# A change to a kernel

A Trainium2 kernel in raw Bass for eight cores. Each change is traced through the code before it is run; then its result is given, and at the end why.

## The inputs

From the reference program:

~~~python
D_MODEL = 1024
BATCH = 8
SEQ = 2048
DEPTH = 1
DEC_BATCH = 128
DEC_SEQ = 8
N_MEM = 256
D_A = 384
D_B = 384
N_XHEADS = 4
XHEAD_DIM = 64
D_X = N_XHEADS * XHEAD_DIM
D_MIX = D_A + D_B + D_X
CONV_A = 3
CONV_B = 31
SPLIT_SIZES = (D_A, D_A, D_A, D_A, D_B, D_B, D_B, D_X, D_X)
D_IN = 4 * D_A + 3 * D_B + 2 * D_X
EPS = 1e-6
def setup_inputs(seed: int = 0) -> dict:
    key = jax.random.key(seed)
    ks = jax.random.split(key, 24)
    f32 = jnp.float32
    nrm = lambda k, shape, s: jax.random.normal(k, shape, f32) * s
    return {
        "x_prompt": nrm(ks[0], (BATCH, SEQ, D_MODEL), 1.0),
        "x_sample": nrm(ks[1], (DEC_BATCH, DEC_SEQ, D_MODEL), 1.0),
        "state_conv_a": nrm(ks[2], (DEPTH, DEC_BATCH, CONV_A - 1, D_A), 1.0),
        "state_conv_b": nrm(ks[3], (DEPTH, DEC_BATCH, CONV_B - 1, D_B), 0.5),
        "cache_mem_k": nrm(ks[4], (DEPTH, DEC_BATCH, N_MEM, N_XHEADS, XHEAD_DIM), 1.0),
        "cache_mem_v": nrm(ks[5], (DEPTH, DEC_BATCH, N_MEM, N_XHEADS, XHEAD_DIM), 1.0),
        "mem_prompt": nrm(ks[6], (BATCH, N_MEM, D_MODEL), 1.0),
        "g_norm": 1.0 + nrm(ks[7], (DEPTH, D_MODEL), 0.02),
        "w_in": nrm(ks[8], (DEPTH, D_MODEL, D_IN), D_MODEL ** -0.5),
        "w_conv_a": nrm(ks[9], (DEPTH, CONV_A, D_A), CONV_A ** -0.5),
        "b_conv_a": nrm(ks[10], (DEPTH, D_A), 0.01),
        "w_conv_b": nrm(ks[11], (DEPTH, CONV_B, D_B), CONV_B ** -0.5),
        "b_conv_b": nrm(ks[12], (DEPTH, D_B), 0.01),
        "ln_g": 1.0 + nrm(ks[13], (DEPTH, D_B), 0.02),
        "ln_b": nrm(ks[14], (DEPTH, D_B), 0.01),
        "w_out": nrm(ks[15], (DEPTH, D_MIX, D_MODEL), D_MIX ** -0.5),
        "g_mem": 1.0 + nrm(ks[16], (DEPTH, D_MODEL), 0.02),
        "w_mem_k": nrm(ks[17], (DEPTH, D_MODEL, D_X), D_MODEL ** -0.5),
        "w_mem_v": nrm(ks[18], (DEPTH, D_MODEL, D_X), D_MODEL ** -0.5),
        "g_final": 1.0 + nrm(ks[19], (D_MODEL,), 0.02),
    }
~~~

## The kernel

This version passes the check below. Parts that the changes do not touch are left out, as marked.

~~~python
import numpy as np
import concourse.bass as bass
import concourse.mybir as mybir
from concourse.bass_utils import run_bass_kernel_spmd
from contextlib import ExitStack
F32 = mybir.dt.float32
BF16 = mybir.dt.bfloat16
AF = mybir.ActivationFunctionType
ALU = mybir.AluOpType
AXX = mybir.AxisListType.X
EPS = 1e-6
NCORES = 8
# ... lines 13 to 24 left out
S = "s"
OUT = [(b, t) for b in (0, 1, 2) for t in range(4)] + [(S, 0)] + [(3, t) for t in range(4)]
NO = {k: i for i, k in enumerate(OUT)}
# ... lines 28 to 60 left out
    def wait_ge(self, sem, n):
        if n > self.seen.get(sem.name, 0):
            self.seen[sem.name] = n
            self.engine.wait_ge(sem, n)
def build_nc():
# ... lines 66 to 84 left out
    yp = dout("yp", (2048, 1024))
    ys = dout("ys", (128, 1024))
# ... lines 87 to 97 left out
    with ExitStack() as es:
# ... lines 99 to 174 left out
        v_xh, v_ht, v_resid, v_norm, v_win, v_mem = sem("x_scaled"), sem("h_copy"), sem("resid"), sem("y_norm"), sem("w_cast_dve"), sem("mem_v")
# ... lines 176 to 185 left out
        d_y = [sem("dma_y%d" % i) for i in range(4)]
# ... lines 187 to 197 left out
        def x_res(k):
            n = NO[k]
            return stg[:, n % 4, :], d_res[n % 4], 16 * (n // 4 + 1)
# ... lines 201 to 215 left out
        def bank_read(k):
# ... lines 217 to 247 left out
            if s == "out":
                return v_resid, 2 * NO[k[1:3]] + k[3] + 1
# ... lines 250 to 279 left out
        def tensor_program(pe):
# ... lines 281 to 357 left out
            def out_proj(b, tiles):
                o = outT_s if b == S else outT
                for grp in (tiles,):
                    banks = {(t, half): free_bank(on, "out", b, t, half) for t in grp for half in range(2)}
                    on.wait_ge(d_wout, 16)
                    for ks in ((0, 1, 6, 7), (2, 3, 4, 5)):
                        for t in grp:
                            for half in range(2):
                                for k in ks:
                                    if b == S:
# ... lines 368 to 458 left out
            for b in range(4):
# ... lines 460 to 471 left out
                if b == 3:
                    out_proj(S, (0,))
# ... lines 474 to 544 left out
        def scalar_program(act):
# ... lines 546 to 626 left out
            def conv_out(b, j):
# ... lines 628 to 637 left out
                if j == 2 and b:
                    on.wait_ge(c_sq2, NO[b - 1, 3] + 1)
# ... lines 640 to 646 left out
            def out_square(b, t):
                n = NO[b, t]
# ... lines 649 to 653 left out
                if b != S:
                    on.wait_ge(*full("lnst", b))
                act.activation(out=yq[2], in_=x_res((b, t))[0], func=AF.Square, accum_out=ss2[:, n % 4:n % 4 + 1]).then_inc(c_sq2, 1)
# ... lines 657 to 721 left out
            for b in range(4):
# ... lines 723 to 728 left out
                if b == 3:
                    out_square(S, 0)
# ... lines 731 to 775 left out
        def vector_program(dve):
# ... lines 777 to 788 left out
            def copy_h(kind, b, t):
# ... lines 790 to 796 left out
                if kind == "s":
                    dst = hT_s[:]
                else:
                    dst = hT[b % 2][:, :, t * 128:(t + 1) * 128]
                    if b >= 2:
                        on.wait_ge(*full("bg", b - 2, 2))
                dve.tensor_tensor(out=dst, in0=src, in1=cst[:, C_GN:C_GN + 8].unsqueeze(2).to_broadcast([128, 8, 128]), op=ALU.mult).then_inc(v_ht, 1)
# ... lines 804 to 904 left out
            def out_norm(b, t):
                n = NO[b, t]
                x = x_res((b, t))[0]
                on.wait_ge(d_gfin, 16)
                on.wait_ge(g_rs2, n + 1)
                for h in LAST_HALVES if (b, t) == (3, 3) else (slice(0, 1024),):
                    dve.scalar_tensor_tensor(out=x[:, h], in0=x[:, h], scalar=rs2[:, n % 4:n % 4 + 1], in1=gfin[:, h], op0=ALU.mult,
                                             op1=ALU.mult).then_inc(v_norm, 1)
            def out_resid(b, t):
                x, s, v = x_res((b, t))
# ... lines 915 to 1001 left out
            for b in range(4):
# ... lines 1003 to 1010 left out
                if b == 3:
                    out_resid(S, 0)
                    out_norm(S, 0)
# ... lines 1014 to 1073 left out
                    copy_h(*nxt[1])
                    scale_x(*nxt[3])
                for jx in range(2):
                    attn_out(b, jx)
                on.wait_ge(g_lnr, b + 1)
                ln_nb(lnt, v_lnnb)
                conv_a(b, 1)
                if g0 is not None:
                    score_max_s(g0 + 1)
                ln_elem(b)
                if nxt:
                    copy_h(*nxt[2])
                for k in nxt[4:]:
                    scale_x(*k)
                if g0 is not None:
                    norm_p_s(g0 + 1)
                out_b(b, 0)
                conv_a(b, 2)
                out_b(b, 1)
                out_b(b, 2)
                for k in nxt[3:]:
                    copy_h(*k)
                if b == 0:
                    glu_s()
                for t in range(4):
                    out_resid(b, t)
                    if t:
                        out_norm(b, t - 1)
                    if g0 is not None and t == 2:
                        turned_p_s(g0 + 1)
                out_norm(b, 3)
                if g0 is not None:
                    mask_o_s(g0 + 1)
                if b == 0:
                    conv_a_s()
        def pool_program(pool):
            on = Waits(pool)
            own = [0]
            def rsqrt(dst, src, mul, n_src, done):
                pool.tensor_scalar(out=dst, in0=src, scalar1=mul, scalar2=EPS, op0=ALU.mult, op1=ALU.add).then_inc(g_self, 1)
                own[0] += 1
                on.wait_ge(g_self, own[0])
                pool.tensor_tensor(out=dst, in0=dst, in1=nhalf[:, 0:n_src], op=ALU.pow).then_inc(done, 1)
            def rsqrt_x(kind, b, t):
                n = NP[kind, b, t]
                on.wait_ge(c_ssq, n + 1)
                if n >= 8:
                    on.wait_ge(v_xh, n - 7)
                rsqrt(rsn[:, n % 8:n % 8 + 1], ssn[:, n % 8:n % 8 + 1], 1.0 / 1024, 1, g_rsn)
            def u_out(b):
                for j in range(3):
                    if b == S:
                        on.wait_ge(v_s, DVE_S["glu"])
                        pool.dma_start(out=uds_v[:, j, :], in_=ubuf_s[:, j, :]).then_inc(d_uw[j], 16)
                    else:
                        on.wait_ge(v_glu, by3(b, j))
                        pool.dma_start(out=ud_v[:, j, 30 + 512 * b:30 + 512 * b + 512], in_=ubuf[:, j, :]).then_inc(d_uw[j], 16)
            def u_in(b):
                n = {0: 1, S: 2, 1: 3, 2: 4, 3: 5}[b]
                if b == S:
                    on.wait_ge(*full("out", 0, 3, 1))
                elif b:
                    on.wait_ge(*full("out", b - 1, 3, 1))
                if b == 1:
                    on.wait_ge(*full("s_conv"))
                for j in range(3):
                    on.wait_ge(d_uw[j], 16 * n)
                    for t in range(4):
                        q = slice(32 * t, 32 * t + 32)
                        if b == S:
                            src = uds[128 * j:128 * j + 128, t:t + 608].rearrange("(g c) w -> c g w", c=32)
                            pool.dma_start(out=u4_s[q, j, :, 0:608], in_=src).then_inc(d_u4[j], 16)
                        else:
                            w = 540 - (t == 3)
                            src = ud[128 * j:128 * j + 128, 512 * b + t:512 * b + t + w].rearrange("(g c) w -> c g w", c=32)
                            pool.dma_start(out=u4[q, j, :, 0:w], in_=src).then_inc(d_u4[j], 16)
            def load_wa(i):
                c = slice(13 + 4 * i, 17 + 4 * i)
                pool.dma_start(out=win[:, c].rearrange("p c k w -> p c (k w)"), in_=w_in[:, c, :], max_dma_last_dim=4096).then_inc(d_wa[i], 16)
            def load_kv(g, part):
# ... lines 1154 to 1175 stand in the diff
            on.wait_ge(g_set, 3)
            pool.memset(u4[96:128, :, :, 539:540], 0.0).then_inc(g_set, 1)
            on.wait_ge(g_set, 4)
            pool.memset(qbd[:], 0.0).then_inc(g_set, 1)
            on.wait_ge(g_set, 5)
            pool.dma_start(out=ud_v[:, :, 0:30], in_=zt[:, :, 0:30]).then_inc(d_zero, 16)
            on.wait_ge(d_cst, 16)
            pool.tensor_tensor(out=w4[:], in0=cst[:, C_E4:C_E4 + 32].unsqueeze(1).to_broadcast([128, 96, 32]),
                               in1=cst[:, C_WC4:C_WC4 + 96].unsqueeze(2).to_broadcast([128, 96, 32]), op=ALU.mult).then_inc(g_w4, 1)
            for t in range(4):
                rsqrt_x("p", 0, t)
            on.wait_ge(d_zero, 16)
            on.wait_ge(*w_loaded(5))
            load_wa(0)
            for b in range(4):
                g0 = GROUP.get(b)
                nxt = NEXT[b]
                u_out(b)
                if b == 0:
                    for k in PREP[4:6]:
                        rsqrt_x(*k)
                    load_wa(1)
                u_in(b)
                if b == 0:
                    load_wa(2)
                if b == 3:
                    out_round(S)
                for k in nxt[:2]:
                    rsqrt_x(*k)
                if b == 0:
                    pool.dma_start(out=wout[:], in_=w_out[:, :, :], max_dma_last_dim=4096).then_inc(d_wout, 16)
                if b == 1:
                    on.wait_ge(v_s, DVE_S["lnvar"])
                    rsqrt(lnt_s[:, :, 2], lnt_s[:, :, 1], 1.0, 1, g_lnrs)
                if g0 is not None:
                    on.wait_ge(*full("s_sc", g0))
                    load_kv(g0 + 1, 0)
                if nxt:
                    rsqrt_x(*nxt[2])
                if g0 is not None:
                    on.wait_ge(*full("s_pv", g0))
                    load_kv(g0 + 1, 1)
                on.wait_ge(v_lnvar, b + 1)
                rsqrt(lnt[:, :, 2], lnt[:, :, 1], 1.0, 4, g_lnr)
                for k in nxt[3:]:
                    rsqrt_x(*k)
                if b == 0:
                    on.wait_ge(d_scb, 16)
                    on.wait_ge(*full("lnst", 0))
                    pool.memset(ubuf_s[:, :, 608:UW], 0.0)
                    pool.tensor_copy(out=ubuf_s[:, :, 0:608].rearrange("p j (s w) -> p j s w", w=38)[:, :, :, 0:30], in_=scbf).then_inc(g_hist, 1)
                    on.wait_ge(g_hist, 1)
                    load_kv(0, 0)
                    load_kv(0, 1)
                    pool.dma_start(out=o_sb_old[:, :, :], in_=scb_rows[:, 8:30, :]).then_inc(d_small[4], 16)
                    u_out(S)
                out_round(b)
                if b == 0:
                    u_in(S)
                if b == 1:
                    on.wait_ge(*full("s_sc", 1))
                    load_kv(2, 0)
                    on.wait_ge(*full("s_pv", 1))
                    load_kv(2, 1)
        def sync_program(sp):
            on = Waits(sp)
            def load_x(kind, b, t):
                k = (kind, b, t)
                n = NP[k]
                x, s, v = x_tile(k)
                if n >= 4:
                    on.wait_ge(v_xh, n - 1 if n >= 6 else n - 3)
                src = {"p": xp, "m": mem, "s": xs}[kind]
                r = b * 512 + t * 128
                sp.dma_start(out=x, in_=src[r:r + 128, :]).then_inc(s, 16)
            def load_w(i):
                kind, c = WSEQ[i]
                if w_before(i) is not None:
                    on.wait_ge(*w_cast(w_before(i)))
                sp.dma_start(out=stg[:, WSLOT[i], :], in_=(w_in if kind == "w" else w_mem)[:, c, :]).then_inc(d_w[WSLOT[i]], 16)
            def load_res(b, t):
                n = NO[b, t]
                x, s, v = x_res((b, t))
                if n < 4:
                    on.wait_ge(*w_cast(12 + n))
                else:
# ... lines 1262 to 1267 stand in the diff
                load_w(i)
            load_x("m", 0, 0)
            load_x("m", 0, 1)
            for i in range(8, 17):
                load_w(i)
            for k in NEXT[0]:
                load_x(*k)
            sp.dma_start(out=cvh_s[:], in_=sca[:, :, :]).then_inc(d_sca, 16)
            sp.dma_start(out=gfin[:], in_=g_final.partition_broadcast(128)).then_inc(d_gfin, 16)
# ... lines 1277 to 1284 stand in the diff
                    on.wait_ge(v_s, DVE_S["cgv"])
                    sp.dma_start(out=o_sa[:, :, :], in_=cvh_s[:]).then_inc(d_small[0], 16)
                if b == 2:
                    load_res(S, 0)
                for k in NEXT[b + 1] if b < 3 else []:
                    load_x(*k)
                if b == 2:
                    on.wait_ge(v_glu, by3(3, 2))
                    sp.dma_start(out=o_pb[:, :, :], in_=u32[:]).then_inc(d_small[1], 16)
            on.wait_ge(v_cgv, by3(3, 2))
            sp.dma_start(out=o_pa[:, :, :], in_=cvh[:]).then_inc(d_small[2], 16)
            for t in range(4):
                n = NO[3, t]
                for i, h in enumerate(LAST_HALVES if t == 3 else (slice(0, 1024),)):
                    on.wait_ge(v_norm, n + 1 + i)
                    sp.dma_start(out=yp[1536 + 128 * t:1664 + 128 * t, h], in_=x_res((3, t))[0][:, h]).then_inc(d_yl[t + i], 16)
            for sl in range(4):
                sp.wait_ge(d_y[sl], 16 * sum(1 for o in OUT if NO[o] % 4 == sl and o[0] != 3))
            for i in range(5):
                sp.wait_ge(d_yl[i], 16)
            for i in range(5):
                sp.wait_ge(d_small[i], 16)
            for i in range(2):
                sp.wait_ge(d_pkv[i], 32)
        block = es.enter_context(nc.Block())
        @block.tensor
        def _(e):
            tensor_program(e)
        @block.scalar
        def _(e):
            scalar_program(e)
        @block.vector
        def _(e):
            vector_program(e)
        @block.gpsimd
        def _(e):
            pool_program(e)
        @block.sync
        def _(e):
            sync_program(e)
    return nc
_NC_CACHE = {}
def chunked(w, order):
    w = w.reshape(8, 128, -1, 128)[:, :, order, :]
    return np.ascontiguousarray(w.transpose(1, 2, 0, 3).reshape(128, len(order), 1024))
def by_channel(a):
    return np.ascontiguousarray(a.reshape(-1, 3, 128).transpose(2, 1, 0))
def kernel(x_prompt, x_sample, state_conv_a, state_conv_b, cache_mem_k, cache_mem_v, mem_prompt,
           g_norm, w_in, w_conv_a, b_conv_a, w_conv_b, b_conv_b, ln_g, ln_b, w_out, g_mem,
           w_mem_k, w_mem_v, g_final):
    f = lambda a: np.ascontiguousarray(np.asarray(a, dtype=np.float32))
    x_prompt, x_sample = f(x_prompt), f(x_sample)
    state_conv_a, state_conv_b = f(state_conv_a), f(state_conv_b)
    cache_mem_k, cache_mem_v, mem_prompt = f(cache_mem_k), f(cache_mem_v), f(mem_prompt)
    if "nc" not in _NC_CACHE:
        _NC_CACHE["nc"] = build_nc()
    nc = _NC_CACHE["nc"]
    cols = np.zeros((128, C_END), np.float32)
    cols[:, C_GN:C_GN + 8] = f(g_norm)[0].reshape(8, 128).T
    cols[:, C_GM:C_GM + 8] = f(g_mem)[0].reshape(8, 128).T
    for c, a in ((C_BCB, b_conv_b), (C_LNG, ln_g), (C_LNB, ln_b), (C_BCA, b_conv_a)):
        cols[:, c:c + 3] = f(a)[0].reshape(3, 128).T
    cols[:, C_WCA:C_WCA + 9] = f(w_conv_a)[0].reshape(3, 3, 128).transpose(2, 1, 0).reshape(128, 9)
    taps = np.zeros((32, 384), np.float32)
    taps[0:31] = f(w_conv_b)[0]
    cols[:, C_WC4:C_WC4 + 96] = taps.reshape(8, 4, 12, 32).transpose(1, 3, 2, 0).reshape(128, 96)
    row = np.arange(128)
    cols[row, C_E4 + row % 32] = 1.0
    cols[row, C_SEL + 8 * (row // 32) + row % 8] = 1.0
    cols[row, C_MASK + row // 8 % 4] = 1.0
    order = [(COL[g] + 128 * j) // 128 for g, j in CHUNKS]
    w_mem = np.concatenate([f(w_mem_k)[0], f(w_mem_v)[0]], axis=1)
    shared = dict(
        w_in=chunked(f(w_in)[0], order), w_mem=chunked(w_mem, [0, 1, 2, 3]),
        w_out=np.ascontiguousarray(f(w_out)[0].reshape(8, 128, 1024).transpose(1, 0, 2)),
        cols=cols, g_final=f(g_final), ident=np.eye(128, dtype=np.float32),
    )
    in_maps = []
    for c in range(NCORES):
        s0, s1 = 16 * c, 16 * (c + 1)
        m = dict(shared)
        m["xp"] = x_prompt[c]
        m["xs"] = np.ascontiguousarray(x_sample[s0:s1].reshape(128, 1024))
        m["mem"] = mem_prompt[c]
        m["sca"] = by_channel(state_conv_a[0, s0:s1])
        m["scb"] = by_channel(state_conv_b[0, s0:s1])
        m["scb_rows"] = np.ascontiguousarray(state_conv_b[0, s0:s1])
# ... lines 1372 to 1379 left out
    y_prompt = np.stack([R[c]["yp"] for c in range(NCORES)], 0)
    y_sample = np.concatenate([R[c]["ys"].reshape(16, 8, 1024) for c in range(NCORES)], 0)
# ... lines 1382 to 1389 left out
~~~

## The check

Each version is built for the chip and then run in the instruction-level simulator with its race detector on. The run must end, and the outputs must be finite and agree with the reference within bounds. A version can fail by a data race, a semaphore race, a deadlock, NaN or inf, wrong values, a read of memory that it has not written, or a refusal by the build. The simulator fills memory that was never written with NaN and refuses most reads of bytes that still belong to an earlier tile. The race detector takes semaphore waits and drains, with what follows from them, as order. Queue order serves between TensorE's matmuls and transposes, except in the row-tile case below; on another engine it does not order a compute instruction's write after an earlier compute instruction's read, whatever the distance. It also counts as data races, when nothing orders them, two engines on one PSUM bank and 32-partition quadrant, reads included; two matmuls from different row tiles of one tiling mode into one bank and quadrant; and two Pool instructions in which different Q7 cores both read or both write the same 16 partitions, the cores being counted from each operand's start partition. A wait on an engine's compute instruction covers its earlier compute instructions. Most reads of SBUF or PSUM bytes last written under another tensor's name are refused, padding included.

## Change 1, to the kernel above

~~~diff
--- before.py
+++ after.py
@@ -1154,22 +1154,12 @@
                 src = (ck, cv)[part]
                 pool.dma_start(out=skv[:, part, :, :], in_=src[:, 4 * g:4 * g + 4, :], max_dma_last_dim=4096).then_inc(d_kv[part], 16)
             def out_round(b):
-                nt = 1 if b == S else 4
-                def store(t):
-                    n = NO[b, t]
-                    on.wait_ge(v_norm, n + 1)
-                    dst = ys[:, :] if b == S else yp[b * 512 + t * 128:b * 512 + (t + 1) * 128, :]
-                    pool.dma_start(out=dst, in_=x_res((b, t))[0]).then_inc(d_y[n % 4], 16)
-                for t in range(nt):
+                for t in range(1 if b == S else 4):
                     n = NO[b, t]
                     on.wait_ge(c_sq2, n + 1)
                     if n >= 4:
                         on.wait_ge(v_norm, n - 3)
                     rsqrt(rs2[:, n % 4:n % 4 + 1], ss2[:, n % 4:n % 4 + 1], 1.0 / 1024, 1, g_rs2)
-                    if t and b != 3:
-                        store(t - 1)
-                if b != 3:
-                    store(nt - 1)
             pool.memset(nhalf[:], -0.5).then_inc(g_set, 1)
             pool.memset(ones[:], 1.0).then_inc(g_set, 1)
             pool.memset(zt[:], 0.0).then_inc(g_set, 1)
@@ -1262,6 +1252,11 @@
                     on.wait_ge(d_y[n % 4], 16 * (n // 4))
                 src = xs[:, :] if b == S else xp[b * 512 + t * 128:b * 512 + (t + 1) * 128, :]
                 sp.dma_start(out=x, in_=src).then_inc(s, 16)
+            def store_y(b, t):
+                n = NO[b, t]
+                on.wait_ge(v_norm, n + 1)
+                dst = ys[:, :] if b == S else yp[b * 512 + t * 128:b * 512 + (t + 1) * 128, :]
+                sp.dma_start(out=dst, in_=x_res((b, t))[0]).then_inc(d_y[n % 4], 16)
             for t in range(4):
                 load_x("p", 0, t)
             for i in range(8):
@@ -1277,8 +1272,13 @@
             on.wait_ge(*full("mkt", 1))
             sp.dma_start(out=scbf.rearrange("p j s w -> p (j s w)"), in_=scb.rearrange("p j w -> p (j w)")).then_inc(d_scb, 16)
             for b in range(4):
+                if b:
+                    for t in range(4):
+                        store_y(b - 1, t)
                 for t in range(4):
                     load_res(b, t)
+                if b == 3:
+                    store_y(S, 0)
                 if b == 0:
                     on.wait_ge(v_s, DVE_S["glu32"])
                     sp.dma_start(out=o_sb_new[:, :, :], in_=us32).then_inc(d_small[3], 16)
~~~

### Trace

1. Hunks in order.
   - Hunk 1 (Pool, `out_round`): the inner `store` goes, with its wait `on.wait_ge(v_norm, n + 1)` and its DMA incrementing `d_y[n % 4]` by 16. The `rsqrt` loop on `rs2`/`ss2` stays.
   - Hunk 2 (SP): a new `store_y(b, t)` with the same wait, destinations `yp`/`ys`, source slot `stg[:, n % 4, :]` and increment on `d_y[n % 4]`.
   - Hunk 3 (SP main loop): for b of 1 to 3, four `store_y(b - 1, t)` come before the four `load_res(b, t)`; for b = 3, `store_y(S, 0)` comes after them.

2. Numbers from `OUT` and `NO`: (0,t) is 0..3, (1,t) is 4..7, (2,t) is 8..11, (S,0) is 12, (3,t) is 13..16. Slots are n % 4, so slot 0 holds n = 0, 4, 8, 12, 16; slot 1 holds 1, 5, 9, 13; slot 2 holds 2, 6, 10, 14; slot 3 holds 3, 7, 11, 15. The stores of b = 3 go to `d_yl`, so `d_y[0]` is raised only by n = 0, 4, 8, 12, one 16 each.

3. Legality of the moved DMA. It copies a [128, 1024] fp32 slot to a [128, 1024] DRAM region with no cast and no accumulate. `sp.dma_start` already stores `yp` at the end of the program in the same form. The bytes of `stg` are written by `load_res` and later by `out_norm`, under the same name. No new tensor appears, and no space changes.

4. Hazards from the waits removed on Pool. Does anything on Pool lean on `v_norm >= n + 1` from the old stores?
   - `rs2` slot n % 4 is rewritten for n. Its last reader is `out_norm` of n - 4, whose `v_norm` count is n - 3. The line `if n >= 4: on.wait_ge(v_norm, n - 3)` is still there and closes that slot.
   - `lnt[:, :, 2]` is rewritten per b. `on.wait_ge(v_lnvar, b + 1)` waits on a DVE instruction of the same b, and a wait on an engine's compute instruction covers its earlier compute instructions, so the previous block's DVE readers are done.
   - `rsn` has its own `v_xh` wait. `u_out` waits on `v_glu`, and `u_in` waits on `full("out", ...)`. None needs the removed wait.

5. Trip b = 0 on SP. No store is issued. `load_res(0, t)` has n < 4 and waits on `w_cast(12 + n)`. The `o_sb_new` and `o_sa` stores follow their `v_s` waits, then `load_x` runs for `NEXT[1]`. After this trip `d_y` is 0 in all four slots.

6. Trip b = 1. `store_y(0, t)` waits `v_norm` 1, 2, 3, 4. Could this stall SP ahead of data that DVE needs for block 0? DVE's b = 0 trip uses `NEXT[0]` tiles, loaded before the SP loop, and residuals n = 0..3, loaded in SP trip 0. So `out_norm(0, 0..3)` can run and `v_norm` reaches 4. The stores raise each `d_y` to 16. `load_res(1, t)`, n = 4..7, waits `d_y[n % 4] >= 16 * 1`; each is satisfied by a store issued earlier on the same queue. The full multiple of 16 is awaited, which is what the Trainium skill's page on DMA bandwidth and descriptors requires before data counts as landed. The overwrite of the slot is therefore ordered behind its store.

7. Trip b = 2, first half. `store_y(1, t)` waits `v_norm` 5..8. DVE block 1 uses `NEXT[1]` from SP trip 0 and residuals 4..7 from SP trip 1, so these waits are met. Each `d_y` reaches 32. `load_res(2, t)`, n = 8..11, waits for 32 and proceeds.

8. Trip b = 2, second half. The context line `if b == 2: load_res(S, 0)` follows. Here n = 12 and n is not below 4, so the branch taken is `on.wait_ge(d_y[n % 4], 16 * (n // 4))`: slot 0, value 16 * 3 = 48. Which stores supply 48? Those of n = 0, 4 and 8. Stores 0 and 4 are issued, giving 32. Store 8 is `store_y(2, 0)`, which now sits at the head of trip b = 3 on this same SP program.

9. Could the wait be skipped or met another way? `Waits.wait_ge` drops a wait only if `seen` already holds that value; the last for `d_y[0]` was 32 from n = 8, so a wait for 48 is emitted. Pool used to issue store 8 in `out_round(2)` independently of SP, which is how the original met it. After hunk 1 no printed Pool line raises `d_y`, and the final `sp.wait_ge(d_y[sl], ...)` only consumes. SP runs its program in order, so it stays at 48 with the semaphore at 32.

10. Do the other engines release it? DVE can finish `out_norm(2, 0)` and raise `v_norm` to 9, yet that only permits a store that SP has not reached. Meanwhile `load_x` for `NEXT[3]`, the b = 3 stores and the end of SP are never issued. `out_resid(S, 0)` lacks its residual as well.

11. Remaining place, trip b = 3. Even past that point, `load_res(3, 3)` has n = 16 and waits `d_y[0] >= 64`, which needs the store of n = 12. `store_y(S, 0)` is placed after the four `load_res(3, t)`. This is a second self-wait of the same kind. The other three loads, n = 13..15, want 48 from n = 9, 10, 11, which `store_y(2, 1..3)` would give.

12. Ranking. The traced slot accesses up to trip 2 are ordered by `v_norm` and `d_y`, so no race shows before the stall. The SP self-wait at `load_res(S, 0)` does not depend on timing: the increment it needs stands later in the same in-order program. The second self-wait at n = 16 is masked by the first. The forecast is a deadlock, met in trip b = 2 of the SP loop.

Verdict before the run: it deadlocks (chance of passing: 2 in 100).

### Result

The version deadlocked.

~~~text
DeadlockException: Deadlock detected!
simulate(): machine quiescent with 5 timeline(s) still parked — deadlock:
  Core 0: SP waits for an instruction of its own.
  Core 0: SP is stuck at I-4705 (EventSemaphore, just before kernel.py:1254): dma_y0 (Sem176) is 32 and must be >= 48. SP I-4710 (DMACopy, kernel.py:1259) would add 16, but comes 5 instructions after this wait, on the same engine; 1 more instruction would add to it.
  Core 0: PL is stuck at I-4564 (EventSemaphore, just before kernel.py:1113): out_square (Sem112) is 12 and must be >= 13. ACT I-3232 (Activation, kernel.py:656) would add 1, but comes 2 instructions after I-3230, where ACT is stuck; 4 more instructions would add to it.
  Core 0: PE is stuck at I-2385 (EventSemaphore, just before kernel.py:299): resid (Sem128) is 24 and must be >= 25. DVE I-4086 (TensorTensor, kernel.py:919) would add 1, but comes 2 instructions after I-4084, where DVE is stuck; 9 more instructions would add to it.
  Core 0: ACT is stuck at I-3230 (EventSemaphore, just before kernel.py:656): resid (Sem128) is 24 and must be >= 26. DVE I-4086 (TensorTensor, kernel.py:919) would add 1, but comes 2 instructions after I-4084, where DVE is stuck; 9 more instructions would add to it.
  Core 0: DVE is stuck at I-4084 (EventSemaphore, just before kernel.py:919): dma_res0 (Sem172) is 48 and must be >= 64. SP I-4706 (DMACopy, kernel.py:1254) would add 16, but comes 1 instruction after I-4705, where SP is stuck; 1 more instruction would add to it.
~~~

## Trying a fix

Step 8 found it: the message's wait at line 1254, dma_y0 32 against 48, is load_res(S, 0), and I-4710 is store_y(2, 0) behind it. Step 11's second slip, 64 for n = 16 before store_y(S, 0), is mended too.

~~~diff
--- before.py
+++ after.py
@@ -1276,8 +1276,10 @@
                     for t in range(4):
                         store_y(b - 1, t)
+                if b == 3:
+                    load_res(S, 0)
                 for t in range(4):
+                    if b == 3 and t == 3:
+                        store_y(S, 0)
                     load_res(b, t)
-                if b == 3:
-                    store_y(S, 0)
                 if b == 0:
                     on.wait_ge(v_s, DVE_S["glu32"])
@@ -1285,6 +1287,4 @@
                     on.wait_ge(v_s, DVE_S["cgv"])
                     sp.dma_start(out=o_sa[:, :, :], in_=cvh_s[:]).then_inc(d_small[0], 16)
-                if b == 2:
-                    load_res(S, 0)
                 for k in NEXT[b + 1] if b < 3 else []:
                     load_x(*k)
~~~

Stores 8 and 12 now precede loads 12 and 16. The new risk is SP's v_glu wait for block 3 before load_res(S, 0). Pool's u_out(3) takes the same wait before out_round(S), so DVE must raise it before out_norm(S, 0), and the failing run had already brought DVE to out_resid(S, 0). What remains is a race hidden by the stall: a left-out access that leaned on Pool's removed v_norm waits. Chance of passing: 86 in 100.

The patched version passed the check.

The run confirms that the reordered SP queue ends and passes the check, a chip not having been tried. The patch cures the fault and leaves all stores on SP. It gives up the early issue of `load_res(S, 0)`, which now stands behind SP's `v_glu` wait and all four stores of block 2, though it needs only the first. Issuing `store_y(2, 0)` ahead of it in trip b = 2, and no longer in trip b = 3, would also meet the first wait. That was not run, and the wait of n = 16 would still need its own move. No run tested the two moves separately.

## Why change 1 failed

One engine's queue runs in order, so a wait cannot be met by a later instruction of that queue. The rule comes from the code and the message. Before the change Pool issued these stores in `out_round`, so SP could wait for them. A chip would hang too (not run); the Trainium skill's page on hangs names unsatisfiable semaphore waits as a cause.

The trace in hindsight. The forecast was right, and by the real cause. Steps 8 and 9 decided it and hold: the first counts the slot-0 stores ahead of the wait, and the second rules out a skipped wait and another source. Step 10's parked DVE is in the message as well. Its `load_x` for `NEXT[3]` is a slip that does not touch the verdict: between I-4706 and I-4710 there is room only for the `v_glu` wait, the `o_pb` store and the `v_norm` wait, so `NEXT[3]` gives SP no load. The second self-wait of step 11 was not reached in the run; the message's "1 more instruction would add to it" on the SP line fits the later store of n = 12. The patched version does not have it, since `store_y(S, 0)` now comes before `load_res(3, 3)`.

To carry over. When stores move onto the queue that also issues the loads reusing their slots, list that queue's order and check, for each wait on the store semaphore, that the stores it counts stand ahead of it, or on another engine that can reach them without this queue's later instructions. Include the waits of loads issued out of the main loop's pattern.
